# A change to a kernel

A Trainium2 kernel in Tile. Each change is traced through the code before it is run; then its result is given, and at the end why.

## The inputs

From the reference program:

~~~python
D_MODEL = 1024
BATCH = 1
SEQ = 512
DEPTH = 2
N_MIXERS = 2
N_CONV = (DEPTH + 1) // 2
N_ATTN = DEPTH // 2
CONV_WIDTH = 31
N_HEADS = 8
HEAD_DIM = D_MODEL // (2 * N_HEADS)
V_DIM = 2 * HEAD_DIM
Q_BLOCK = 128
NUM_BUCKETS = 32
MAX_EXACT = NUM_BUCKETS // 2
MAX_DISTANCE = 128
D_FF = int(math.ceil(8 * D_MODEL / 3 / 256) * 256)
PLE_DIM = 256
EPS = 1e-6
kernel_name = "hybrid_conformer_diffattn_trunk"
_drawn_inputs = setup_inputs
def setup_inputs(seed: int = 0) -> dict:
    key = jax.random.key(seed)
    ks = iter(jax.random.split(key, 64))
    f32 = jnp.float32
    def nrm(shape, scale):
        return jax.random.normal(next(ks), shape, f32) * scale
    def gain(shape):
        return 1.0 + nrm(shape, 0.05)
    D = D_MODEL
    return {
        "x": nrm((BATCH, SEQ, D), 1.0),
        "p": nrm((DEPTH, BATCH, SEQ, PLE_DIM), 1.0),
        "conv_norm_g": gain((N_CONV, D)),
        "conv_w_pw1": nrm((N_CONV, D, 2 * D), D ** -0.5),
        "conv_b_pw1": nrm((N_CONV, 2 * D), 0.02),
        "conv_dw_w": nrm((N_CONV, CONV_WIDTH, D), CONV_WIDTH ** -0.5),
        "conv_dw_b": nrm((N_CONV, D), 0.02),
        "conv_ln_g": gain((N_CONV, D)),
        "conv_ln_b": nrm((N_CONV, D), 0.02),
        "conv_w_pw2": nrm((N_CONV, D, D), D ** -0.5),
        "conv_b_pw2": nrm((N_CONV, D), 0.02),
        "attn_norm_g": gain((N_ATTN, D)),
        "attn_w_qkv": nrm((N_ATTN, D, 3 * D), D ** -0.5),
        "attn_q_norm_g": gain((N_ATTN, HEAD_DIM)),
        "attn_k_norm_g": gain((N_ATTN, HEAD_DIM)),
        "attn_lambda_q1": nrm((N_ATTN, HEAD_DIM), 0.1),
        "attn_lambda_k1": nrm((N_ATTN, HEAD_DIM), 0.1),
        "attn_lambda_q2": nrm((N_ATTN, HEAD_DIM), 0.1),
        "attn_lambda_k2": nrm((N_ATTN, HEAD_DIM), 0.1),
        "attn_sub_norm_g": gain((N_ATTN, V_DIM)),
        "attn_w_o": nrm((N_ATTN, D, D), D ** -0.5),
        "rel_bias": nrm((NUM_BUCKETS, N_HEADS), 0.5),
        "ffn_norm_g": gain((DEPTH, D)),
        "ffn_w_gate": nrm((DEPTH, D, D_FF), D ** -0.5),
        "ffn_w_up": nrm((DEPTH, D, D_FF), D ** -0.5),
        "ffn_w_down": nrm((DEPTH, D_FF, D), D_FF ** -0.5),
        "ple_norm_g": gain((DEPTH, D)),
        "ple_w_gate": nrm((DEPTH, D, D), D ** -0.5),
        "ple_w_proj": nrm((DEPTH, PLE_DIM, D), PLE_DIM ** -0.5),
    }
def setup_inputs(seed=0):
    import zlib
    import numpy as np
    out = dict(_drawn_inputs(seed))
    spreads = {}
    factors = {'conv_b_pw1': 3.077,
     'conv_ln_b': 3.371,
     'attn_q_norm_g': 3.123,
     'attn_k_norm_g': 3.233,
     'attn_lambda_k1': 2.939,
     'attn_lambda_k2': 4.573,
     'attn_sub_norm_g': 2.749,
     'ple_norm_g': 5.69}
    for name, (base, spread) in spreads.items():
        noise = np.random.default_rng([zlib.crc32(name.encode()), seed]).standard_normal(out[name].shape)
        drawn = base * np.exp(spread * noise) if base else spread * noise
        out[name] = __import__('jax').numpy.asarray(drawn.astype(out[name].dtype))
    for name, factor in factors.items():
        out[name] = (out[name] * factor).astype(out[name].dtype)
    return out
~~~

## The kernel

This version passes the check below.

~~~python
import math
from functools import partial
from contextlib import ExitStack, nullcontext
import numpy as np
import concourse.bass as bass
import concourse.tile as tile
from concourse import mybir
from concourse._compat import with_exitstack
from concourse.masks import make_identity
F32 = mybir.dt.float32
F32R = mybir.dt.float32r
AF = mybir.ActivationFunctionType
ALU = mybir.AluOpType
AX = mybir.AxisListType
PSUM = bass.MemoryType.PSUM
DRAM = bass.MemoryType.DRAM
P = 128
S = 512
D = 1024
NC = D // P
NH = 8
DH = 64
KW = 31
DFF = 2816
FC = DFF // P
PARTS = [(0, 8), (8, 8), (16, 6)]
EPS = 1e-6
LAMBDA_INIT = 0.8 - 0.6 * math.exp(-0.3 * 1)
NEG = -1.0e30
RW = 640
VEC = {}
_at = 0
for _n, _c in (
    ("conv_g", 8), ("b_pw1", 16), ("dw_b", 8), ("ln_g", 8), ("ln_b", 8), ("b_pw2", 8),
    ("attn_g", 8), ("ffn_g0", 8), ("ffn_g1", 8), ("ple_g0", 8), ("ple_g1", 8),
    ("sub_g", 1), ("q_g", 1), ("k_g", 1),
):
    VEC[_n] = (_at, _c)
    _at += _c
NV = _at
SHIFT = 1
WARM = 9
ALONE = (7,)
CUTS = 2
PE_TAPS = (0, 0, 0, 0, 0, 0, 0, 8)
POOL_TAPS = (10, 0, 11, 0, 11, 0, 0, 8)
PHASED = (1, 3, 5, 6)
NPH = 4
FG = P // NPH
LAGS = (KW + NPH - 2) // NPH + 1
LEAD = LAGS - 1
TAPS = []
for _c in range(NC):
    if _c in PHASED:
        TAPS += [(_c, g, m) for g in range(NPH) for m in (0, 4)] + [(_c, None, LAGS - 1)]
    else:
        TAPS += [(_c, j) for j in range(0, PE_TAPS[_c], 4)]
KDUP = "G"
HALVES = slice(0, DH), slice(DH, P)
LT = 2
LA = 3
SQ_ACT = True
PACK = True
E1 = True
GLO = 1
H2 = S // 2
LATE = {1: [(f"A{i}", 1, 2) for i in (0, 1, 2, 3)], 6: [(f"A{i}", 1, 2) for i in (4, 5, 6, 7)], 7: [(f"A{i}", 1, 2) for i in (8, 9, 10, 11)]}
WT = [("wth", 2, 2), ("wth", 2, 2), ("wtl", 2, 2), ("wtl", 2, 2)]
SPACE = (
    ({3: [("C0", 2, 4)] * 2, 4: [("C1", 2, 4)] * 2, 2: [("C2", 2, 4)] * 2, 5: WT, **LATE}, "C5", ("C3", "C3")),
    ({3: [("C0", 2, 4)] * 2, 4: [("C1", 2, 4)] * 2, 2: [(f"D{i}", 1, 2) for i in (0, 1, 4, 5)], 5: WT, **LATE}, "C5", ("C2", "C3")),
)
PLAIN = ((0, 0), (0, 1))
QKV = (("q", 0, (0, 0, 0, 0)), ("v", 0, (0, 1, 1, 0)), ("q", 1, (1, 1, 2, 2)), ("q", 2, (0, 1, 2, 0)), ("v", 1, (1, 2, 2, 2)), ("q", 3, (0, 2, 0, 1)))
@with_exitstack
def trunk(ctx, tc, xT, pT, wts, diag, dww, vec, rel, onehot, lamv, out):
    nc = tc.nc
    V, A, G, T = nc.vector, nc.scalar, nc.gpsimd, nc.tensor
    pool = ctx.enter_context(tc.tile_pool(name="sb", bufs=1))
    psum = ctx.enter_context(tc.tile_pool(name="ps", bufs=1, space=PSUM))
    dram = ctx.enter_context(tc.tile_pool(name="dr", bufs=1, space=DRAM))
    uid = [0]
    def sb(shape, tag, bufs, dt=F32):
        uid[0] += 1
        return pool.tile(shape, dt, tag=tag, name=f"{tag}_{uid[0]}", bufs=bufs)
    def ps(tag, bufs, shape=(P, S)):
        uid[0] += 1
        return psum.tile(list(shape), F32, tag=tag, name=f"{tag}_{uid[0]}", bufs=bufs)
    mm = lambda: ps("mm", 4)
    sc = lambda: ps("sc", 2)
    tp = lambda: ps("tp", 2)
    wk = lambda dt=F32, shape=(P, S): sb(list(shape), "wk", 4, dt)
    big = lambda dt=F32, shape=(P, S): sb(list(shape), "big", 5, dt)
    f = lambda ap: ap.bitcast(F32)
    vt = sb([P, 480], "vec", 1)[:, :NV]
    nc.scalar.dma_start(vt, vec)
    def col(name, i=0):
        a, _ = VEC[name]
        return vt[:, a + i : a + i + 1]
    ident = sb([P, P], "ident", 1)
    make_identity(nc, ident)
    ones_r = sb([P, P], "ones", 1, F32R)
    ones = f(ones_r)
    mhalf = sb([P, 2 * P], "mhalf", 1)[:, :8]
    V.memset(mhalf, -0.5)
    t = wk()[:, 0:P]
    V.memset(t, 1.0)
    V.tensor_copy(ones_r, t)
    t = tp()
    for k in range(WARM):
        T.matmul(t[:, 0:P], ident, ones, start=True, stop=True)
    wnext = [0]
    loaded = [None]
    def weight(n=1024, pieces=1, between=(), eng=V, after=None):
        i = wnext[0]
        wnext[0] += 1
        raw = sb([P, 1024], "wraw", 2)
        hi = sb([P, 1024], "whi", 4, F32R)
        lo = sb([P, 1024], "wlo", 4, F32R)
        for k in range(pieces):
            cut = slice(k * n // pieces, (k + 1) * n // pieces)
            loaded[0] = nc.sync.dma_start(raw[:, cut], wts[i, :, cut])
            if k < len(between):
                between[k]()
            A.copy(hi[:, cut], raw[:, cut])
            with tc.issue_after(after.ins) if after else nullcontext():
                eng.tensor_tensor(lo[:, cut], raw[:, cut], f(hi[:, cut]), ALU.subtract)
        return hi, lo
    def mm3(acc, a, b, first, last):
        (ah, al), (bh, bl) = a, b
        T.matmul(acc, al, bh, start=first, stop=False)
        T.matmul(acc, ah, bl, start=False, stop=False)
        return T.matmul(acc, ah, bh, start=False, stop=last)
    def wpart(w, k):
        return tuple(t[:, k * P : (k + 1) * P] for t in w)
    def both(t):
        return t[:, 0], t[:, 1]
    h = [sb([P, S], f"h{c}", 1) for c in range(NC)]
    def split_scaled(src, scale, hi, lo):
        A.activation(hi, src, AF.Copy, scale=scale)
        V.scalar_tensor_tensor(lo, src, scale, f(hi), ALU.mult, ALU.subtract)
    class Norm:
        def __init__(self, g, acc_engine=None):
            self.g, self.u, self.acc = g, [], sb([P, S], "acc", 1)
            self.eng = acc_engine or G
        def chunk(self, c):
            hi = sb([P, S], f"A{2 * c}", 1, F32R)
            lo = sb([P, S], f"A{2 * c + 1}", 1, F32R)
            split_scaled(h[c], col(self.g, c), hi, lo)
            self.u.append((hi, lo))
            if c == 0:
                A.activation(self.acc, h[c], AF.Square)
            else:
                sq = wk()
                self.square = A.activation(sq, h[c], AF.Square)
                self.last = self.eng.tensor_tensor(self.acc, self.acc, sq, ALU.add)
        def columns(self):
            t = tp()
            for b in range(4):
                T.matmul(t[:, b : b + 1], self.acc[:, b * P : (b + 1) * P], ones[:, 0:1], start=True, stop=True)
            return rsqrt_cols(t[:, 0:4], 4, 1.0 / D)
        def diagonal(self):
            self.dg = diagonal(self.columns())
        def rows(self):
            r = sb([P, S], "rb", 1)
            A.copy(r, spread(self.dg))
            return r
    last_v = [None]
    last_pow = [None]
    def rsqrt_cols(src, n, inv):
        v = sb([P, P // 2], "v8", 2)[:, :8]
        last_v[0] = V.tensor_scalar(v[:, :n], src, inv, EPS, ALU.mult, ALU.add)
        r = sb([P, P // 2], "r8", 2)[:, :8]
        last_pow[0] = G.tensor_tensor(r[:, :n], v[:, :n], mhalf[:, :n], ALU.pow)
        return r[:, :n]
    def diagonal(r):
        dg = wk()
        V.tensor_tensor(
            dg.rearrange("p (b t) -> p b t", b=4),
            ident.unsqueeze(1).to_broadcast([P, 4, P]),
            r.unsqueeze(2).to_broadcast([P, 4, P]),
            ALU.mult,
        )
        return dg
    def spread(dg):
        t = tp()
        T.matmul(t, ones, dg, start=True, stop=True)
        return t
    norm = Norm("conv_g")
    def load(c):
        return lambda: nc.sync.dma_start(h[c], xT[c])
    w0 = weight(pieces=2, between=(load(0),))
    norm.chunk(0)
    w1 = weight(pieces=2, between=(load(1), load(2)))
    pair_loads = [loaded[0]]
    pairs = [(w1, w0)]
    for c in range(3, NC):
        load(c)()
    dwt = sb([P, NC * KW], "C4", 2)
    nc.sync.dma_start(dwt, dww)
    for c in range(1, NC):
        norm.chunk(c)
    def pfeatures(layer, parts):
        for k, (hi, lo) in enumerate(parts):
            raw = sb([P, 1024], "wraw", 2)[:, :S]
            nc.sync.dma_start(raw, pT[layer, :, k * S : (k + 1) * S])
            A.copy(hi, raw)
            (G if layer == 0 else V).tensor_tensor(lo, raw, f(hi), ALU.subtract)
        return parts
    ph = pfeatures(0, [(sb([P, S], t, 2, F32R), sb([P, S], t, 2, F32R)) for t in ("wth", "wtl")])
    last_product = [None]
    def project(ph, m, w, o, step=lambda: None):
        acc = mm()
        for k in range(2):
            last_product[0] = mm3(acc, wpart(w, 2 * (m % 4) + k), ph[k], k == 0, k == 1)
            step()
        A.copy(o, acc)
        return o
    y = []
    PAD = KW - 1
    ups = {}
    accs = {}
    last_tap = [None]
    rb = None
    def half(w):
        acc = mm()
        for k in range(NC):
            mm3(acc, wpart(w, k), norm.u[k], k == 0, k == NC - 1)
        return acc
    def wt(c, j):
        return dwt[:, c * KW + j : c * KW + j + 1]
    def after_weights(c):
        return tc.issue_after(pair_loads[c].ins)
    def pe_taps(c):
        acc = accs[c] = sc() if c < NC - 2 else mm()
        if c in PHASED:
            return phased_taps(c, acc)
        for j in range(PE_TAPS[c]):
            if j % 4 == 0:
                n = min(4, PE_TAPS[c] - j)
                dg = sb([P, 4, P], f"D{2 + j // 4}", 1)
                with after_weights(c):
                    nc.sync.dma_start(dg[:, :n], diag[TAPS.index((c, j)), :, :n])
            last_tap[0] = T.matmul(
                acc, dg[:, j % 4], ups[c][:, j : j + S], start=(j == 0), stop=(j == PE_TAPS[c] - 1)
            )
    def phased_in(c, src):
        d = dram.tile([P, S], F32, tag=f"pi{c}", name=f"pi{c}")
        nc.sync.dma_start(d, src)
        xs = ups[c] = sb([P, NPH, LEAD + P], "C1", 2)
        G.memset(xs[:, :, :LEAD], 0.0)
        for i in range(NPH):
            nc.sync.dma_start(
                xs[i * FG : (i + 1) * FG, :, LEAD:],
                bass.AP(d.tensor, d.offset + i * P, [[S, FG], [FG * S, NPH], [1, P]]),
            )
    def phased_mats(c):
        i = TAPS.index((c, 0, 0))
        mats, k = [], 0
        for g in range(NPH):
            if g < 2:
                two = []
                for m in range(2):
                    two.append(sb([P, 4, P], f"D{(i + k) % 6}", 1))
                    nc.sync.dma_start(two[m], diag[i + 2 * g + m])
                    k += 1
            else:
                both_ = sb([P, 2, 4, P], "C5", 2)
                two = both_[:, 0], both_[:, 1]
                for m in range(2):
                    nc.sync.dma_start(two[m], diag[i + 2 * g + m])
            mats.append(two)
            if g == 0:
                last = sb([P, 4, P], f"D{(i + k) % 6}", 1)
                nc.sync.dma_start(last, diag[i + 2 * NPH])
                k += 1
        return mats, last
    def phased_taps(c, acc):
        with after_weights(c):
            mats, last = phased_mats(c)
        for g in range(NPH):
            for m in range(LAGS):
                w = last[:, g] if m == LAGS - 1 else mats[g][m // 4][:, m % 4]
                last_tap[0] = T.matmul(
                    acc[:, g * P : (g + 1) * P], w, ups[c][:, g, LEAD - m : LEAD - m + P],
                    start=(m == 0), stop=(m == LAGS - 1),
                )
    def phased_out(c):
        o = big()
        A.copy(o, accs[c])
        d = dram.tile([P, S], F32, tag=f"po{c}", name=f"po{c}")
        nc.scalar.dma_start(d, o)
        both_ = sb([P, 2, S], f"B{c}", 1)
        for g in range(NPH):
            nc.sync.dma_start(
                both_[g * FG : (g + 1) * FG, 1].rearrange("p (r n) -> p r n", r=NPH),
                bass.AP(d.tensor, d.offset + g * P, [[S, FG], [FG * S, NPH], [1, P]]),
            )
        tok = "p (n r) -> p n r"
        V.scalar_tensor_tensor(
            both_[:, 0].rearrange(tok, r=NPH), both_[:, 1].rearrange("p (r n) -> p n r", r=NPH), col("dw_b", c),
            shrow.rearrange(tok, r=NPH), ALU.add, ALU.add,
        )
        y.append(both_[:, 0])
    def other_taps(c):
        if c in PHASED:
            return phased_out(c)
        up, acc = ups[c], accs[c]
        tap = lambda j: up[:, j : j + S]
        a, b = PE_TAPS[c], PE_TAPS[c] + POOL_TAPS[c]
        pacc = wk()
        for j in range(a, b):
            if j == a:
                A.activation(pacc, tap(j), AF.Identity, scale=wt(c, j), bias=col("dw_b", c))
            else:
                pr = sb([P, S], f"C{2 + j % 2}", 2)
                A.activation(pr, tap(j), AF.Copy, scale=wt(c, j))
                G.tensor_tensor(pacc, pacc, pr, ALU.add)
        yc = sb([P, 2, S], f"B{c}", 1)
        if c == 0:
            sums["acc"] = yc[:, 1]
        yc = yc[:, 0]
        alone = c in ALONE
        sum_ = sc() if alone else acc
        if c == 0:
            V.tensor_scalar(sum_, tap(b), wt(c, b), None, ALU.mult)
        else:
            V.scalar_tensor_tensor(sum_, tap(b), wt(c, b), shrow, ALU.mult, ALU.add)
        for j in range(b + 1, KW):
            V.scalar_tensor_tensor(sum_, tap(j), wt(c, j), sum_, ALU.mult, ALU.add)
        V.tensor_tensor(yc, sum_, pacc, ALU.add)
        if alone:
            last_add[0] = V.tensor_tensor(yc, acc, yc, ALU.add)
        y.append(yc)
    shrow = sb([P, S], "shrow", 1)
    sums = {}
    macc = sb([P, S], "acc", 1)
    last_moment = [None]
    last_add = [None]
    def moments(c):
        if c == 0:
            t = tp()
            T.matmul(t, ones, y[0], start=True, stop=True)
            A.activation(shrow, t, AF.Copy, scale=-1.0 / P)
            V.scalar_tensor_tensor(y[0], t, -1.0 / P, y[0], ALU.mult, ALU.add)
            A.activation(sums["acc"], y[0], AF.Square)
            return
        sq = sums["sq"] = wk()
        A.activation(sq, y[c], AF.Square)
        if c == NC - 1:
            return
        eng = G if c < NC - 2 else V
        eng.tensor_tensor(sums["acc"], sums["acc"], sq, ALU.add)
        if c > 1:
            eng.tensor_tensor(macc, y[1] if c == 2 else macc, y[c], ALU.add)
    def add_moments(a, b, first, last):
        for k in range(8):
            src = (b if k < 4 else a)[:, k % 4 * P : (k % 4 + 1) * P]
            last_moment[0] = T.matmul(sums["cols"][:, k : k + 1], src, ones[:, 0:1], start=first and k == 0, stop=last and k == 7)
        T.matmul(sums["mean"], ones, a, start=first, stop=last)
    for c in range(NC):
        wa, wg = pairs[c]
        if c == 0:
            pg = half(wg)
            norm.diagonal()
            pa = half(wa)
            rb = norm.rows()
        if c + 1 < NC:
            pairs.append((weight(), weight())[::-1])
            pair_loads.append(loaded[0])
        if c > 0:
            pg = half(wg)
            if c - 1 not in PHASED:
                pe_taps(c - 1)
            pa = half(wa)
            if c - 1 in PHASED:
                pe_taps(c - 1)
        tg, ta = big(), big()
        V.tensor_tensor(tg, pg, rb, ALU.mult)
        gated = A.activation(tg, tg, AF.Sigmoid, bias=col("b_pw1", 8 + c))
        if c == NC - 1:
            with tc.issue_after(gated.ins):
                A.activation(sb([P, 8], "lam", 1), vt[:, :8], AF.Silu)
        V.tensor_tensor(ta, pa, rb, ALU.mult)
        if c in PHASED:
            up = big()
            phases, tok = "p (r n) -> p n r", "p (n r) -> p n r"
            V.scalar_tensor_tensor(
                up.rearrange(phases, r=NPH), ta.rearrange(tok, r=NPH), col("b_pw1", c),
                tg.rearrange(tok, r=NPH), ALU.add, ALU.mult,
            )
            phased_in(c, up)
        else:
            up = ups[c] = sb([P, S + PAD], "C0", 2)
            G.memset(up[:, :PAD], 0.0)
            V.scalar_tensor_tensor(up[:, PAD:], ta, col("b_pw1", c), tg, ALU.add, ALU.mult)
        if c > 0:
            other_taps(c - 1)
        if c == 1:
            moments(0)
        elif c > 3:
            moments(c - 3)
    pe_taps(NC - 1)
    other_taps(NC - 1)
    for c in range(NC - 3, NC):
        moments(c)
    pp = []
    def factor(after):
        m = len(pp)
        if m < 6:
            o = sb([P, S], f"D{m}", 1)
        elif m == 6:
            pw.append(sb([P, 2, S], "C4", 2))
            o = pw[2][:, 0]
        else:
            o = pw[2][:, 1]
        with tc.issue_after(after[0].ins):
            pp.append(project(ph, m, pw[m // 4], o))
    pw = [weight(), weight()]
    sums["mean"], sums["cols"] = tp(), tp()[:, 0:8]
    for _ in range(4):
        factor(last_tap)
    with tc.issue_after(last_product[0].ins):
        add_moments(y[NC - 1], sums["sq"], True, False)
        add_moments(macc, sums["acc"], False, True)
    for _ in range(2):
        factor(last_moment)
    vs = sb([P, P // 2], "v8", 2)[:, :8]
    V.tensor_scalar(vs, sums["cols"], 1.0 / D, None, ALU.mult)
    V.tensor_tensor(vs[:, 4:8], vs[:, 4:8], vs[:, 4:8], ALU.mult)
    V.tensor_tensor(vs[:, 0:4], vs[:, 0:4], vs[:, 4:8], ALU.subtract)
    r = rsqrt_cols(vs[:, 0:4], 4, 1.0)
    dg = wk()
    for b in range(4):
        A.activation(dg[:, b * P : (b + 1) * P], ident, AF.Copy, scale=r[:, b : b + 1])
    lrow = tp()
    with tc.issue_after(last_product[0].ins):
        last_product[0] = T.matmul(lrow, ones, dg, start=True, stop=True)
    for _ in range(2):
        factor(last_product)
    with tc.issue_after(last_pow[0].ins):
        drow = wk()
        A.mul(drow, sums["mean"], -1.0 / D)
        for c in range(NC):
            if c < 3:
                V.scalar_tensor_tensor(y[c], sums["mean"], -1.0 / D, y[c], ALU.mult, ALU.add)
            else:
                G.tensor_tensor(y[c], y[c], drow, ALU.add)
    z = []
    scaled = []
    with tc.manual_schedule(engines={V.engine, A.engine}):
        for c in range(NC + 2):
            if c < NC:
                scaled.append(V.tensor_tensor(y[c], y[c], lrow, ALU.mult))
                A.activation(y[c], y[c], AF.Silu, scale=col("ln_g", c), bias=col("ln_b", c))
                z.append((sb([P, S], f"A{2 * c}", 1, F32R), sb([P, S], f"A{2 * c + 1}", 1, F32R)))
                A.copy(z[c][0], y[c])
            if c >= 2:
                V.tensor_tensor(z[c - 2][1], y[c - 2], f(z[c - 2][0]), ALU.subtract)
    def linear(n_in, src, consume, group0=1, before=None, after=None, first=(None,) * 3):
        m = 0
        while m < NC:
            g = group0 if m == 0 else 1
            ws = [weight(n_in * P, after=first[i] if m == 0 else None) for i in range(g)]
            accs = [mm() for _ in range(g)]
            for k in range(n_in):
                if before:
                    before(k)
                for w_, a_ in zip(ws, accs):
                    mm3(a_, wpart(w_, k), src[k], k == 0, k == n_in - 1)
                    if after:
                        after()
            for i in range(g):
                consume(m + i, accs[i])
            m += g
    norm = Norm("ffn_g0")
    def add_conv(m, acc):
        V.scalar_tensor_tensor(h[m], acc, col("b_pw2", m), h[m], ALU.add, ALU.add)
        norm.chunk(m)
    linear(NC, z, add_conv, 3, first=(None, last_add[0], scaled[1]))
    def ffn(norm, after, space):
        homes, rtags, dtags = space
        rb = None
        def home(t, n, size):
            if size == 4:
                w = sb([P, 4, H2], t, n, F32R)
                return [w[:, 0:2], w[:, 2:4]]
            return [sb([P, 2, H2], t, n, F32R)]
        def combinations():
            us = []
            for c in range(NC):
                if c % 2 == 0:
                    us.append(sb([P, 2, S], f"B{4 + c // 2}", 1))
                V.scalar_tensor_tensor(us[c // 2][:, c % 2], h[c], col(norm.g, c), rb, ALU.mult, ALU.mult)
            part = lambda k, t: [us[2 * k + j][:, :, t * H2 : (t + 1) * H2] for j in range(2)]
            b11, b12, b21, b22 = part(0, 0), part(0, 1), part(1, 0), part(1, 1)
            made = {}
            for name, x, y, op in (
                (3, b22, b12, ALU.subtract), (4, b11, b21, ALU.subtract), (2, b11, None, None), (5, b22, None, None),
                (1, b11, b22, ALU.add), (6, b11, b12, ALU.add), (7, b21, b22, ALU.add),
            ):
                places = [home(*t) for t in homes[name]]
                his, los = places[: len(places) // 2], places[len(places) // 2 :]
                his, los = [t for p in his for t in p], [t for p in los for t in p]
                for j in range(2):
                    t = x[j]
                    if y:
                        t = wk(F32, (P, 2, H2))
                        G.tensor_tensor(t, x[j], y[j], op)
                    A.copy(his[j], t)
                    V.tensor_tensor(los[j], t, f(his[j]), ALU.subtract)
                made[name] = [(his[k // 2][:, k % 2], los[k // 2][:, k % 2]) for k in range(4)]
            return made
        turn = [0]
        def two_parts(raw):
            n = raw.shape[-1]
            hi = sb([P, 1024], "whi", 4, F32R)[:, :n]
            lo = sb([P, 1024], "wlo", 4, F32R)[:, :n]
            A.copy(hi, raw)
            V.tensor_tensor(lo, raw, f(hi), ALU.subtract)
            return [tuple(t[:, j : j + S] for t in (hi, lo)) for j in range(0, n, S)]
        def operands(i):
            turn[0] += 1
            r1 = sb([P, 1024], "wraw", 2)
            nc.sync.dma_start(r1, wts[i])
            r2 = sb([P, 1024], rtags, 2)
            nc.sync.dma_start(r2, wts[i + 2])
            nc.gpsimd.dma_start(r2[:, :S], wts[i + 2, :, S:], accum_op=ALU.add)
            d = sb([P, 1024], dtags[turn[0] % 2], 2)
            G.tensor_tensor(d[:, :S], r1[:, :S], r2[:, S:], ALU.subtract)
            G.tensor_tensor(d[:, S:], r1[:, :S], r1[:, S:], ALU.add)
            w = {}
            (w[3],) = two_parts(r1[:, :S])
            nc.gpsimd.dma_start(r1, wts[i + 2], accum_op=ALU.add)
            w[2], w[4] = two_parts(r2)
            w[1], w[5] = two_parts(d)
            w[6], w[7] = two_parts(r1)
            return w
        def swapped(t):
            return bass.AP(t.tensor, t.offset + H2, [list(t.ap[0]), [-H2, 2], [1, H2]])
        def halves(t):
            return t.rearrange("p (a s) -> p a s", a=2)
        def strassen(i, b):
            w = operands(i)
            def product(acc, name):
                for k in range(4):
                    mm3(acc, wpart(w[name], k), b[name][k], k == 0, k == 3)
            vp, qp, mp, xp = mm(), mm(), tp(), sc()
            product(vp[:, H2:], 3)
            product(vp[:, :H2], 4)
            o1, o2 = big(), wk()
            A.copy(o2, vp)
            product(qp[:, H2:], 2)
            product(qp[:, :H2], 5)
            V.tensor_tensor(halves(o2), swapped(qp), halves(o2), ALU.subtract)
            product(mp[:, :H2], 1)
            A.copy(o1[:, :H2], mp[:, :H2])
            A.mul(o1[:, H2:], mp[:, :H2], -1.0)
            V.tensor_tensor(o1, vp, o1, ALU.add)
            V.tensor_tensor(o1, o1, qp, ALU.subtract)
            product(xp[:, H2:], 6)
            product(xp[:, :H2], 7)
            V.tensor_tensor(o1, xp, o1, ALU.add)
            return o1, o2
        comb = None
        for at, (f0, n) in enumerate(PARTS):
            hid = []
            for pair in range(n // 2):
                hi, lo = (sb([P, 2, S], f"B{2 * pair + k}", 1, F32R) for k in range(2))
                for k in range(2):
                    hid.append((hi[:, k], lo[:, k]))
                if (at, pair) in PLAIN:
                    for i in range(2):
                        wg, wu = weight(), weight()
                        pg, pu = mm(), mm()
                        for k in range(NC):
                            mm3(pg, wpart(wg, k), norm.u[k], k == 0, k == NC - 1)
                        if rb is None:
                            norm.diagonal()
                        for k in range(NC):
                            mm3(pu, wpart(wu, k), norm.u[k], k == 0, k == NC - 1)
                        if rb is None:
                            rb = norm.rows()
                        tg, tu = big(), big()
                        V.tensor_tensor(tg, pg, rb, ALU.mult)
                        A.activation(tg, tg, AF.Silu)
                        V.tensor_tensor(tu, pu, rb, ALU.mult)
                        V.tensor_tensor(tu, tu, tg, ALU.mult)
                        A.copy(hi[:, i], tu)
                        V.tensor_tensor(lo[:, i], tu, f(hi[:, i]), ALU.subtract)
                    continue
                if comb is None:
                    comb = combinations()
                i = wnext[0]
                wnext[0] += 4
                gs = strassen(i, comb)
                for t in gs:
                    A.activation(t, t, AF.Silu)
                us = strassen(i + 1, comb)
                for o, (t, g) in enumerate(zip(us, gs)):
                    V.tensor_tensor(t, t, g, ALU.mult)
                    step = H2 - S if o else H2 + S
                    hs, ls = (bass.AP(x.tensor, x.offset + (S if o else 0), [list(x.ap[0]), [step, 2], [1, H2]]) for x in (hi, lo))
                    A.copy(hs, halves(t))
                    V.tensor_tensor(ls, halves(t), f(hs), ALU.subtract)
            def add(m, acc):
                V.tensor_tensor(h[m], acc, h[m], ALU.add)
                if at == len(PARTS) - 1:
                    after.chunk(m)
            linear(n, hid, add, 2)
    def ple(norm, pp, after, last_cuts=1):
        def sums(m, cuts=1):
            w = weight()
            for i in range(cuts):
                cut = slice(i * S // cuts, (i + 1) * S // cuts)
                acc = mm()[:, cut]
                for k in range(NC):
                    mm3(acc, wpart(w, k), tuple(t[:, cut] for t in norm.u[k]), k == 0, k == NC - 1)
                yield m, acc, cut
        def gate(m, acc, cut):
            t = big()[:, cut]
            V.tensor_tensor(t, acc, rb[:, cut], ALU.mult)
            A.activation(t, t, AF.Sigmoid)
            V.tensor_tensor(t, t, pp[m][:, cut], ALU.mult)
            V.tensor_tensor(h[m][:, cut], h[m][:, cut], t, ALU.add)
            after(m, cut)
        first = list(sums(0))
        norm.diagonal()
        second = list(sums(1))
        rb = norm.rows()
        for part in first + second:
            gate(*part)
        for m in range(2, NC):
            for part in sums(m, last_cuts if m == NC - 1 else 1):
                gate(*part)
    n2 = Norm("ple_g0")
    ffn(norm, n2, SPACE[0])
    norm = Norm("attn_g")
    ple(n2, pp, lambda m, cut: norm.chunk(m))
    rl = sb([33, NH], "big", 5)
    V.memset(rl, 1.0)
    oh = sb([33, RW], "C0", 2)
    with tc.issue_after(n2.square.ins):
        nc.scalar.dma_start(rl[0:32, :], rel)
        nc.scalar.dma_start(oh, onehot)
    brow = sb([NH, RW], "C1", 2)
    for k in range(2):
        t = tp()
        T.matmul(t[0:NH, 0 : RW // 2], rl, oh[:, k * (RW // 2) : (k + 1) * (RW // 2)], start=True, stop=True)
        V.tensor_copy(brow[:, k * (RW // 2) : (k + 1) * (RW // 2)], t[0:NH, 0 : RW // 2])
    scr = dram.tile([NH, RW], F32, tag="scr", name="scr")
    nc.scalar.dma_start(scr, brow)
    def bias(hd):
        b = sb([P, S], "bias", 2)
        nc.scalar.dma_start(b, bass.AP(scr.tensor, scr.offset + hd * RW, [[1, P], [1, S]]))
        return b
    lv = wk(F32, (P, 4, DH))
    nc.scalar.dma_start(lv, bass.AP(lamv.tensor, lamv.offset, [[0, P], [DH, 4], [1, DH]]))
    V.tensor_tensor(lv[:, 0:2], lv[:, 0:2], lv[:, 2:4], ALU.mult)
    lam = sb([P, 8], "lam", 1)
    V.tensor_reduce(out=lam[:, 0:2], in_=lv[:, 0:2], op=ALU.add, axis=AX.X)
    A.activation(lam[:, 0:2], lam[:, 0:2], AF.Exp)
    V.tensor_tensor(lam[:, 2:3], lam[:, 1:2], lam[:, 0:1], ALU.subtract)
    V.tensor_scalar(lam[:, 3:4], lam[:, 2:3], -LAMBDA_INIT, None, ALU.add)
    mlam = lam[:, 3:4]
    gains = lam[:, 4:6]
    V.tensor_scalar(gains[:, 0:1], col("q_g"), float(DH) ** -0.5, None, ALU.mult)
    V.tensor_scalar(gains[:, 1:2], col("sub_g"), 1.0 - LAMBDA_INIT, None, ALU.mult)
    u = norm.u
    rcol = [None]
    def slab(n=0):
        ws = [weight(eng=G if i < n else V) for i in range(4)]
        return [
            tuple(t[:, j * S : (j + 1) * S] for t in ws[k])
            for k in range(4)
            for j in range(2)
        ]
    def tokens(ws, tb, between=()):
        acc = mm()
        for k in range(NC):
            a = tuple(t[:, tb * P : (tb + 1) * P] for t in u[k])
            mm3(acc, a, ws[k], k == 0, k == NC - 1)
            if k < len(between) and between[k]:
                between[k]()
        if rcol[0] is None:
            r = sb([P, 4], "rcol", 1)
            V.tensor_copy(r, norm.columns())
            rcol[0] = r
        return acc, rcol[0][:, tb : tb + 1]
    val = {}
    def values(s, ws, tb, between):
        acc, r = tokens(ws, tb, between)
        vt_ = sb([P, 4, 2, P], f"B{4 * s + tb}", 1, F32R)
        a3 = acc.rearrange("p (h d) -> p h d", h=4)
        A.activation(vt_[:, :, 0, :], a3, AF.Copy, scale=r)
        V.scalar_tensor_tensor(vt_[:, :, 1, :], a3, r, f(vt_[:, :, 0, :]), ALU.mult, ALU.subtract)
        for i in range(4):
            val[4 * s + i, tb] = vt_[:, i].rearrange("p a d -> p (a d)")
    qk = {}
    def unit(pair, ws, tb, between):
        if tb == 0:
            qk[pair] = [sb([P, 2, S], f"C{i}", 2, F32R) for i in range(6)]
            for c in range(2):
                with tc.issue_after(n2.last.ins):
                    G.memset(f(qk[pair][4 + c][HALVES[1 - c]]), 0.0)
        acc, r = tokens(ws, tb, between)
        q = big()
        A.activation(q, acc, AF.Copy, scale=r)
        sq = wk()
        if SQ_ACT:
            A.activation(sq, acc, AF.Square, scale=r)
        else:
            G.tensor_tensor(sq, q, q, ALU.mult)
        ss = sb([P, P // 2], "v8", 2)[:, :8]
        V.tensor_reduce(out=ss, in_=sq.rearrange("p (g d) -> p g d", g=8), op=ALU.add, axis=AX.X)
        rs = rsqrt_cols(ss, 8, 1.0 / DH)
        q3 = q.rearrange("p (g d) -> p g d", g=8)
        G.tensor_tensor(q3, q3, rs.unsqueeze(2).to_broadcast([P, 8, DH]), ALU.mult)
        return pair, tb, q
    def unit_end(pair, tb, q):
        t = tp()
        for i in range(4):
            T.transpose(t[:, i * P : (i + 1) * P], q[:, i * P : (i + 1) * P], ident)
        t4 = t.rearrange("p (h c t) -> p h c t", h=2, c=2)
        cut = slice(tb * P, (tb + 1) * P)
        qs, ks, kl = qk[pair][0:2], qk[pair][2:4], qk[pair][4:6]
        qg, kg = gains[:, 0:1], col("k_g")
        for c in range(2):
            own, other = HALVES[c], HALVES[1 - c]
            A.activation(qs[c][own, :, cut], t4[own, :, 0], AF.Copy, scale=qg[own])
            A.activation(ks[c][own, :, cut], t4[own, :, 1], AF.Copy, scale=kg[own])
            if KDUP == "A":
                A.activation(ks[c][other, :, cut], t4[own, :, 1], AF.Copy, scale=kg[own])
            else:
                G.tensor_copy(ks[c][other, :, cut], f(ks[c][own, :, cut]))
        for c in range(2):
            own, other = HALVES[c], HALVES[1 - c]
            V.scalar_tensor_tensor(
                qs[c][other, :, cut], t4[own, :, 0], qg[own], f(qs[c][own, :, cut]), ALU.mult, ALU.subtract)
            V.scalar_tensor_tensor(
                kl[c][own, :, cut], t4[own, :, 1], kg[own], f(ks[c][own, :, cut]), ALU.mult, ALU.subtract)
    biases = {}
    stats = {}
    state = {}
    def stage_s(hd, qb):
        if qb == 0:
            biases[hd] = bias(hd)
        b = biases[hd]
        n = (qb + 1) * P
        brev = bass.AP(b.tensor, b.offset + (S - 1) - (S - n), [list(b.ap[0]), [-1, n]])
        qs, ks, kl = qk[hd // 2][0:2], qk[hd // 2][2:4], qk[hd // 2][4:6]
        i = hd % 2
        if qb == 0:
            stats[hd] = sb([P, 4, 6], "st", 2)
        es, st = [], stats[hd][:, qb]
        for c in range(2):
            cut = slice(qb * P, (qb + 1) * P)
            if not PACK or n > S // 2:
                acc = sc()
            elif c == 0:
                both = sc()
                acc = both[:, : S // 2]
            else:
                acc = both[:, S // 2 :]
            T.matmul(acc[:, :n], qs[c][:, i, cut], ks[c][:, i, 0:n], start=True, stop=False)
            T.matmul(acc[:, :n], qs[c][:, i, cut], kl[c][:, i, 0:n], start=False, stop=True)
            e = sb([P, S], ("acc", "rb")[qb % 2], 1) if c and E1 else big()
            V.tensor_tensor_reduce(
                out=e[:, :n], in0=acc[:, :n], in1=brev, scale=-1.0, scalar=3.0e38,
                op0=ALU.add, op1=ALU.min, accum_out=st[:, c : c + 1],
            )
            A.activation(e[:, :n], e[:, :n], AF.Exp, scale=-1.0, bias=st[:, c : c + 1], accum_out=st[:, 2 + c : 3 + c])
            es.append(e)
        V.reciprocal(st[:, 4:5], st[:, 3:4])
        V.scalar_tensor_tensor(st[:, 5:6], st[:, 4:5], mlam, st[:, 2:3], ALU.mult, ALU.mult)
        V.scalar_tensor_tensor(es[0][:, :n], es[1][:, :n], st[:, 5:6], es[0][:, :n], ALU.mult, ALU.add)
        state[hd, qb] = es[0]
    def stage_t(hd, qb):
        w_ = state[hd, qb]
        n = (qb + 1) * P
        t = tp()
        for k in range(qb + 1):
            T.transpose(t[:, k * P : (k + 1) * P], w_[:, k * P : (k + 1) * P], ident)
        hi, lo = sb([P, S], "wth", 2, F32R), sb([P, S], "wtl", 2, F32R)
        A.copy(hi[:, :n], t[:, :n])
        V.tensor_tensor(lo[:, :n], t[:, :n], f(hi[:, :n]), ALU.subtract)
        state[hd, qb] = hi, lo
    oacc = {}
    osb = {}
    def stage_a(hd, qb):
        if qb % 2 == 0:
            oacc[hd, qb // 2] = mm()
        o = oacc[hd, qb // 2][:, (qb % 2) * 2 * P : (qb % 2 + 1) * 2 * P]
        hi, lo = state[hd, qb]
        for k in range(qb + 1):
            cut = slice(k * P, (k + 1) * P)
            T.matmul(o, hi[:, cut], val[hd, k], start=(k == 0), stop=False)
            T.matmul(o[:, 0:P], lo[:, cut], val[hd, k][:, 0:P], start=False, stop=(k == qb))
        if qb % 2 == 1:
            if qb == 1:
                osb[hd] = sb([P, S], f"D{hd % 6}", 1)
            half = osb[hd][:, (qb // 2) * 2 * P : (qb // 2 + 1) * 2 * P].rearrange("p (a d) -> p a d", a=2)
            t4 = oacc[hd, qb // 2].rearrange("p (a c d) -> p a c d", a=2, c=2)
            A.copy(half, t4[:, :, 1])
            V.tensor_tensor(half, t4[:, :, 0], half, ALU.add)
        if qb == 3:
            o_ = osb[hd]
            sq = wk()
            A.activation(sq, o_, AF.Square)
            ss = sb([P, P // 2], "v8", 2)[:, :8]
            V.tensor_reduce(out=ss[:, 0:4], in_=sq.rearrange("p (g d) -> p g d", g=4), op=ALU.add, axis=AX.X)
            r0 = sb([P, 4], "r0", 1)
            V.reciprocal(r0, stats[hd][:, :, 2])
            V.tensor_tensor(ss[:, 0:4], ss[:, 0:4], r0, ALU.mult)
            V.tensor_tensor(ss[:, 0:4], ss[:, 0:4], r0, ALU.mult)
            rs = rsqrt_cols(ss[:, 0:4], 4, 1.0 / P)
            V.tensor_tensor(rs, rs, r0, ALU.mult)
            o3 = o_.rearrange("p (g d) -> p g d", g=4)
            G.tensor_tensor(o3, o3, rs.unsqueeze(2).to_broadcast([P, 4, P]), ALU.mult)
    ot = {}
    def stage_o(hd):
        t = tp()
        for i in range(4):
            T.transpose(t[:, i * P : (i + 1) * P], osb[hd][:, i * P : (i + 1) * P], ident)
        hi = sb([P, S], f"A{2 * hd}", 1, F32R)
        lo = sb([P, S], f"A{2 * hd + 1}", 1, F32R)
        split_scaled(t, gains[:, 1:2], hi, lo)
        ot[hd] = (hi, lo)
    todo = [(hd, qb) for hd in range(NH) for qb in range(4)]
    stages = []
    for n in range(len(todo) + LA):
        for stage, at in ((stage_s, n), (stage_t, n - LT), (stage_a, n - LA)):
            if 0 <= at < len(todo):
                stages.append((n, partial(stage, *todo[at])))
    def take(n):
        got, stages[:n] = [s for _, s in stages[:n]], []
        return got
    waiting = None
    for what, at, pace in QKV:
        ws = slab(GLO if at > 0 else 0)
        for tb in range(4):
            between = take(3 * pace[tb])
            between += [None] * (6 - len(between))
            if waiting:
                between.append(partial(unit_end, *waiting))
                waiting = None
            if what == "v":
                values(at, ws, tb, between)
            else:
                waiting = unit(at, ws, tb, between)
    unit_end(*waiting)
    done = [0]
    def step():
        if stages:
            n, s = stages.pop(0)
            s()
        else:
            n = 99
        while done[0] < NH and (n - LA - 3) // 4 > done[0]:
            stage_o(done[0])
            done[0] += 1
    ph = pfeatures(1, [both(sb([P, 2, S], t, 2, F32R)) for t in ("C0", "C1")])
    pp = []
    for m in range(NC):
        if m % 4 == 0:
            w = weight()
        step()
        if m < 2:
            o = sb([P, S], f"D{m + 2}", 1)
        elif m % 2 == 0:
            o2 = sb([P, 2, S], f"C{m // 2 + 1}", 2)
            o = o2[:, 0]
        else:
            o = o2[:, 1]
        pp.append(project(ph, m, w, o, step))
    def heads_until(k):
        while done[0] <= k:
            step()
    norm = Norm("ffn_g1")
    def add_attn(m, acc):
        V.tensor_tensor(h[m], acc, h[m], ALU.add)
        norm.chunk(m)
    linear(NC, ot, add_attn, 2, heads_until, step)
    n2 = Norm("ple_g1")
    ffn(norm, n2, SPACE[1])
    def store(m, cut):
        nc.sync.dma_start(out[m][:, cut], h[m][:, cut])
    ple(n2, pp, store, CUTS)
def _stationary(w):
    k, n = w.shape
    return w.reshape(k // P, P, n // P, P).transpose(2, 1, 0, 3).reshape(n // P, P, k)
def _moving(w):
    return w.reshape(4, 2, P, S).transpose(0, 2, 1, 3).reshape(4, P, 2 * S)
def _onehot():
    i = np.arange(RW)
    n = i - (P - 1)
    m = np.maximum(n, 1).astype(np.float32)
    large = 16 + (np.log(m / np.float32(16)) / np.float32(math.log(8)) * np.float32(16)).astype(np.int32)
    b = np.where(n < 16, np.maximum(n, 0), np.minimum(large, 31))
    oh = np.zeros((33, RW), np.float32)
    keep = n >= 0
    oh[b[keep], i[keep]] = 1.0
    oh[32, ~keep] = NEG
    return oh
def _layout(a):
    def pad(t):
        return np.concatenate([t, np.zeros(t.shape[:2] + (1024 - t.shape[2],), t.dtype)], 2) if t.shape[2] < 1024 else t
    tiles = []
    pw1 = _stationary(a["conv_w_pw1"][0])
    for c in range(NC):
        tiles += [pw1[8 + c], pw1[c]]
    def proj(i):
        t = _stationary(a["ple_w_proj"][i])
        return [t[4 * j : 4 * j + 4].transpose(1, 0, 2).reshape(P, 1024) for j in range(2)]
    def ffn(i):
        g, u = _stationary(a["ffn_w_gate"][i]), _stationary(a["ffn_w_up"][i])
        r = []
        for f0, n in PARTS:
            for c in range(f0, f0 + n):
                r += [g[c], u[c]]
            r += list(pad(_stationary(a["ffn_w_down"][i][f0 * P : (f0 + n) * P])))
        return r
    tiles += proj(0)
    tiles += list(_stationary(a["conv_w_pw2"][0]))
    tiles += ffn(0)
    tiles += list(_stationary(a["ple_w_gate"][0]))
    qkv = a["attn_w_qkv"][0]
    for what, at, _ in QKV:
        if what == "v":
            slab = qkv[:, 2 * D + at * S : 2 * D + (at + 1) * S]
        else:
            cols = []
            for hd in (2 * at, 2 * at + 1):
                cols += [qkv[:, hd * P : (hd + 1) * P], qkv[:, D + hd * P : D + (hd + 1) * P]]
            slab = np.concatenate(cols, 1)
        tiles += list(_moving(slab))
    tiles += proj(1)
    tiles += list(_stationary(a["attn_w_o"][0]))
    tiles += ffn(1)
    tiles += list(_stationary(a["ple_w_gate"][1]))
    dw = a["conv_dw_w"][0].reshape(KW, NC, P)
    diag = np.zeros((len(TAPS), P, 4, P), dw.dtype)
    f = np.arange(FG)
    for i, (c, *at) in enumerate(TAPS):
        if c not in PHASED:
            for k in range(min(4, PE_TAPS[c] - at[0])):
                diag[i, np.arange(P), k, np.arange(P)] = dw[at[0] + k, c]
            continue
        g0, m0 = at
        for k in range(4):
            g, m = (k, m0) if g0 is None else (g0, m0 + k)
            for a_ in range(NPH):
                for b_ in range(NPH):
                    lag = NPH * m + b_ - a_
                    if 0 <= lag < KW:
                        diag[i, a_ * FG + f, k, b_ * FG + f] = dw[KW - 1 - lag, c, g * FG + f]
    def chunks(v):
        return v.reshape(-1, P).T
    vecs = {
        "conv_g": a["conv_norm_g"][0], "b_pw1": a["conv_b_pw1"][0], "dw_b": a["conv_dw_b"][0],
        "ln_g": a["conv_ln_g"][0], "ln_b": a["conv_ln_b"][0], "b_pw2": a["conv_b_pw2"][0],
        "attn_g": a["attn_norm_g"][0], "ffn_g0": a["ffn_norm_g"][0], "ffn_g1": a["ffn_norm_g"][1],
        "ple_g0": a["ple_norm_g"][0], "ple_g1": a["ple_norm_g"][1], "sub_g": a["attn_sub_norm_g"][0],
        "q_g": np.tile(a["attn_q_norm_g"][0], 2), "k_g": np.tile(a["attn_k_norm_g"][0], 2),
    }
    cols = [chunks(vecs[n]) for n in VEC]
    return {
        "xT": a["x"][0].T.reshape(NC, P, S),
        "pT": a["p"][:, 0].transpose(0, 2, 1).reshape(2, 2, P, S).transpose(0, 2, 1, 3).reshape(2, P, 2 * S),
        "wts": np.stack(tiles),
        "diag": diag,
        "dww": dw.transpose(2, 1, 0).reshape(P, NC * KW),
        "vec": np.concatenate(cols, 1),
        "rel": a["rel_bias"],
        "onehot": _onehot(),
        "lamv": np.stack([a[f"attn_lambda_{n}"][0] for n in ("q1", "q2", "k1", "k2")]),
    }
def kernel(**inputs):
    import concourse.bacc as bacc
    from concourse.bass_utils import run_bass_kernel_spmd
    arrays = {k: np.ascontiguousarray(v) for k, v in _layout({k: np.asarray(v) for k, v in inputs.items()}).items()}
    nc = bacc.Bacc("TRN2", target_bir_lowering=False, num_devices=1, dynamic_dma_scratch_size=2048)
    ins = {
        k: nc.dram_tensor(f"in_{k}", v.shape, mybir.dt.from_np(v.dtype), kind="ExternalInput").ap()
        for k, v in arrays.items()
    }
    out = nc.dram_tensor("out_t", (NC, P, S), F32, kind="ExternalOutput").ap()
    with tile.TileContext(nc, schedule_with_timeline_sim=True) as tc:
        trunk(tc, *ins.values(), out)
    r = run_bass_kernel_spmd(nc, [{f"in_{k}": v for k, v in arrays.items()}], core_ids=[0])
    got = np.asarray(r.results[0]["out_t"])
    return np.ascontiguousarray(got.reshape(D, S).T)[None]
~~~

## The check

Each version is built for the chip and then run in the instruction-level simulator with its race detector on. The run must end, and the outputs must be finite and agree with the reference within bounds. A version can fail by a data race, a semaphore race, a deadlock, NaN or inf, wrong values, a read of memory that it has not written, or a refusal by the build. The simulator fills memory that was never written with NaN and refuses most reads of bytes that still belong to an earlier tile. Tile gives a tile its slot at its first write; tiles of one tag take their slots in the order in which the code first writes them, while other ready work may be reordered; a deadlock over slots is found when the kernel is built.

## Change 1, to the kernel above

~~~diff
--- before.py
+++ after.py
@@ -67,10 +67,10 @@
 LATE = {1: [(f"A{i}", 1, 2) for i in (0, 1, 2, 3)], 6: [(f"A{i}", 1, 2) for i in (4, 5, 6, 7)], 7: [(f"A{i}", 1, 2) for i in (8, 9, 10, 11)]}
 WT = [("wth", 2, 2), ("wth", 2, 2), ("wtl", 2, 2), ("wtl", 2, 2)]
 SPACE = (
-    ({3: [("C0", 2, 4)] * 2, 4: [("C1", 2, 4)] * 2, 2: [("C2", 2, 4)] * 2, 5: WT, **LATE}, "C5", ("C3", "C3")),
-    ({3: [("C0", 2, 4)] * 2, 4: [("C1", 2, 4)] * 2, 2: [(f"D{i}", 1, 2) for i in (0, 1, 4, 5)], 5: WT, **LATE}, "C5", ("C2", "C3")),
+    ({3: [("C0", 2, 4)] * 2, 4: [("C1", 2, 4)] * 2, 2: [("C2", 2, 4)] * 2, 5: WT, **LATE}, "C5", ("C3", "C3"), ("C3", "C3", "C5", "C5")),
+    ({3: [("C0", 2, 4)] * 2, 4: [("C1", 2, 4)] * 2, 2: [(f"D{i}", 1, 2) for i in (0, 1, 4, 5)], 5: WT, **LATE}, "C5", ("C2", "C3"), ("C2", "C3", "C5", "C5")),
 )
-PLAIN = ((0, 0), (0, 1))
+PLAIN = ((0,0),(0,1),(0,2))
 QKV = (("q", 0, (0, 0, 0, 0)), ("v", 0, (0, 1, 1, 0)), ("q", 1, (1, 1, 2, 2)), ("q", 2, (0, 1, 2, 0)), ("v", 1, (1, 2, 2, 2)), ("q", 3, (0, 2, 0, 1)))
 @with_exitstack
 def trunk(ctx, tc, xT, pT, wts, diag, dww, vec, rel, onehot, lamv, out):
@@ -479,7 +479,7 @@
         norm.chunk(m)
     linear(NC, z, add_conv, 3, first=(None, last_add[0], scaled[1]))
     def ffn(norm, after, space):
-        homes, rtags, dtags = space
+        homes, rtags, dtags, utags = space
         rb = None
         def home(t, n, size):
             if size == 4:
@@ -490,7 +490,7 @@
             us = []
             for c in range(NC):
                 if c % 2 == 0:
-                    us.append(sb([P, 2, S], f"B{4 + c // 2}", 1))
+                    us.append(sb([P, 2, S], utags[c // 2], 2))
                 V.scalar_tensor_tensor(us[c // 2][:, c % 2], h[c], col(norm.g, c), rb, ALU.mult, ALU.mult)
             part = lambda k, t: [us[2 * k + j][:, :, t * H2 : (t + 1) * H2] for j in range(2)]
             b11, b12, b21, b22 = part(0, 0), part(0, 1), part(1, 0), part(1, 1)
@@ -521,7 +521,7 @@
             return [tuple(t[:, j : j + S] for t in (hi, lo)) for j in range(0, n, S)]
         def operands(i):
             turn[0] += 1
-            r1 = sb([P, 1024], "wraw", 2)
+            r1 = sb([P, 1024], "C4" if turn[0] % 3 == 0 else "wraw", 2)
             nc.sync.dma_start(r1, wts[i])
             r2 = sb([P, 1024], rtags, 2)
             nc.sync.dma_start(r2, wts[i + 2])
~~~

### Trace

1. The hunks.
- `SPACE` gains `utags`: ("C3","C3","C5","C5") for layer 0, ("C2","C3","C5","C5") for layer 1. `PLAIN` gains (0,2).
- `ffn` unpacks `utags`.
- The four `us` tiles [P,2,S] move from B4..B7 to `utags`, bufs 2.
- `r1` in `operands` takes tag "C4" (2 slots) on every third turn, otherwise "wraw".

2. Weight order. A plain pair calls `weight()` four times, and a Strassen pair does `wnext[0] += 4`. Both consume g,u,g,u from `_layout`, so pair (0,2) turning plain keeps every index.

3. `PLAIN`. Pair 2 now writes B4 and B5 as `hi`/`lo` before `combinations()`. This no longer collides with `us`, which has left the B tags. Pair 3 allocates B6 and B7, first written after its Strassen calls. The LATE homes A0..A11 need `norm.u` released; its last readers are pair 2's matmuls, all earlier in the code. At that point `rb` is set, from pair 0.

4. Sizes. Each `us` tile is 2×512×4 = 4096 B per partition. C2 and C3 already hold [P,1024] `d` tiles, C5 holds `r2`, and C4 holds `sb([P, 2, S], "C4", 2)`. All are 4096 B with bufs 2, so no tag grows.

5. Layer 0 slots. us0 and us1 take both C3 slots, us2 and us3 both C5 slots. Earlier C3 tenants (`pr`) and C5 tenants (`both_` matrices) are released in the convolution. The `us` readers are the seven combinations, whose homes are C0, C1, C2, wth/wtl and A. C0 (`up`), C1 (`xs`), C2 (`pr`) and wth/wtl (`ph`) are all released by then. Do `r2` (C5) or `d` (C3) block something that `us` needs? They follow `us` in tag order, and the combinations read only `us` and `wk`, so `us` is released without them.

6. One queue subtlety: the `r2` DMA on sync waits for a C5 slot. The combinations need no sync DMA, so this closes no cycle.

7. Layer 0, C4. Does `r1` fit? The tenants are `dwt`, released after the taps, and `pw[2]`, which holds pp[6] and pp[7] until `ple` gates m=6,7 after the FFN. One slot remains. Strassen pairs number 1+4+3 = 8, giving turns 1..16, and C4 is used at turns 3, 6, 9, 12, 15. Each `r1` is released by `two_parts(r1)` in its own turn, so one slot serves them in sequence.

8. Layer 1, which slots does `pp` hold? m=0,1 take D2 and D3. `f"C{m // 2 + 1}"` gives m=2,3 → C2, m=4,5 → C3, m=6,7 → C4, one slot each, live through the FFN. The other slot of each last held `qk[3]` tiles (C0..C5), released after the final `stage_s`. So C2, C3 and C4 each have one free slot, and C5 has two.
- us0 takes the free C2 slot, us1 the free C3 slot, us2 and us3 take C5.
- Homes: C0×2 and C1×2 (`ph` released after the projections), D0, D1, D4, D5 (`osb` released at `stage_o`), wth/wtl, and A. None is C2 or C3, so `us` drains.
- `d` then alternates C3 and C2 in the free slot, after us1 and us0 are released.
- `r1` uses the free C4 slot at turns 3..15; `turn` is reset per `ffn` call.

9. Within `operands` at turn 3. `r1` is written by the sync DMA, read by two G ops and by `two_parts(r1[:, :S])`. It is then accumulated by `nc.gpsimd.dma_start(r1, wts[i + 2], accum_op=ALU.add)` and read by the last `two_parts`. The Trainium skill, DMA: Bandwidth & Descriptors, requires an accumulating DMA to wait for other accesses of its bytes. Tile's dependences among `r1`'s own accesses follow the tile, not the tag, so the same waits are generated between them. The plain DMA fully writes `r1` before any read. The whi/wlo use per turn stays at four tiles each.

10. dtypes. `us`, `r1` and `d` are F32 tiles in tags that also hold F32R tiles. The new `us` tiles are written by V and read by G, A and V, never by a matmul, so no float32r operand rule is touched. All eight halves `us[c // 2][:, c % 2]` are written before `part` reads them.

11. PSUM. The extra plain pair takes two more pg/pu pairs from mm (4 slots), each released by V multiplies into `big`. No new bank is shared.

12. Weighing. No fault was found. The riskiest new access is layer 1's `us` in C2 and C3 and `r1` in C4, each beside a live `pp` tile. It is closed by `o2 = sb([P, 2, S], f"C{m // 2 + 1}", 2)`, which holds only one of two slots, and by homes that avoid those tags. A slot deadlock from reordering is the residual risk. The forecast is a pass.

Verdict before the run: it passes the check (chance of passing: 85 in 100).

### Result

The version passed the check.

## Why change 1 passed

A near version deadlocked:

~~~text
DeadlockException: Deadlock detected!
Tile C4_579_3188 (needed by I-3189, InstDMACopy from kernel.py::525) is waiting for a slot of tag 'C4' of pool 'sb' (bufs=2); all of that tag's slots are held by C4_271_1385, C4_526_2810.
Tile C5_544_2936 (needed by I-2937, InstDMACopy from kernel.py::527) is waiting for a slot of tag 'C5' of pool 'sb' (bufs=2); all of that tag's slots are held by C5_476_2426, C5_527_2812.
Tile B4_422_2218 (needed by I-2219, InstTensorScalarPtr from kernel.py::494) is waiting for a slot of tag 'B4' of pool 'sb' (bufs=1); all of that tag's slots are held by B4_398_2074.
[cut]
~~~

From that version to this one:

~~~diff
--- before.py
+++ after.py
@@ -68,8 +68,8 @@
 WT = [("wth", 2, 2), ("wth", 2, 2), ("wtl", 2, 2), ("wtl", 2, 2)]
 SPACE = (
-    ({3: [("C0", 2, 4)] * 2, 4: [("C1", 2, 4)] * 2, 2: [("C2", 2, 4)] * 2, 5: WT, **LATE}, "C5", ("C3", "C3")),
-    ({3: [("C0", 2, 4)] * 2, 4: [("C1", 2, 4)] * 2, 2: [(f"D{i}", 1, 2) for i in (0, 1, 4, 5)], 5: WT, **LATE}, "C5", ("C2", "C3")),
+    ({3: [("C0", 2, 4)] * 2, 4: [("C1", 2, 4)] * 2, 2: [("C2", 2, 4)] * 2, 5: WT, **LATE}, "C5", ("C3", "C3"), ("C3", "C3", "C5", "C5")),
+    ({3: [("C0", 2, 4)] * 2, 4: [("C1", 2, 4)] * 2, 2: [(f"D{i}", 1, 2) for i in (0, 1, 4, 5)], 5: WT, **LATE}, "C5", ("C2", "C3"), ("C2", "C3", "C5", "C5")),
 )
-PLAIN = ((0, 0), (0, 1), (0, 2))
+PLAIN = ((0,0),(0,1),(0,2))
 QKV = (("q", 0, (0, 0, 0, 0)), ("v", 0, (0, 1, 1, 0)), ("q", 1, (1, 1, 2, 2)), ("q", 2, (0, 1, 2, 0)), ("v", 1, (1, 2, 2, 2)), ("q", 3, (0, 2, 0, 1)))
 @with_exitstack
@@ -480,5 +480,5 @@
     linear(NC, z, add_conv, 3, first=(None, last_add[0], scaled[1]))
     def ffn(norm, after, space):
-        homes, rtags, dtags = space
+        homes, rtags, dtags, utags = space
         rb = None
         def home(t, n, size):
@@ -491,5 +491,5 @@
             for c in range(NC):
                 if c % 2 == 0:
-                    us.append(sb([P, 2, S], f"B{4 + c // 2}", 1))
+                    us.append(sb([P, 2, S], utags[c // 2], 2))
                 V.scalar_tensor_tensor(us[c // 2][:, c % 2], h[c], col(norm.g, c), rb, ALU.mult, ALU.mult)
             part = lambda k, t: [us[2 * k + j][:, :, t * H2 : (t + 1) * H2] for j in range(2)]
~~~

The easiest break was tag B4. With (0,2) in `PLAIN`, pair 2 allocates `sb([P, 2, S], f"B{2 * pair + k}", 1, F32R)`, which takes B4 and B5 with one slot each. These `hid` tiles are read by `linear(n, hid, add, 2)`, whose sums also need pair 3.

In the near version pair 3 called `combinations()`, which allocated `us` with `f"B{4 + c // 2}"` and one slot. The first `us` tile waited for B4. B4 is freed only after `linear`, `linear` needs pair 3's Strassen products, and those need `us`. The message shows this: `B4_422_2218`, needed by I-2219, waits on `B4_398_2074`, which is pair 2's `hi`. The `uid` count agrees: after 398 come pair 2's `lo`, its 20 weight, `mm` and `big` tiles and pair 3's `hi` and `lo`, so 422 is the first `us` tile. The C4 and C5 waits are likely later `r1` and `r2` loads stuck behind that cycle.

The rule comes from the code and the message: a tile waits until a slot of its tag is released. The original kernel was safe because its plain pairs used only B0..B3.

The line that keeps this version right is `us.append(sb([P, 2, S], utags[c // 2], 2))`. Layer 0 uses both slots of C3 and both of C5. Layer 1 uses the C2 and C3 slots beside `pp`, and both of C5. The readers of `us` need none of those slots. The near version's deadlock was found at build, so no program reached a chip.

The trace in hindsight. Step 3 decided it: pair 2 takes B4 and B5, and `us` "has left the B tags". The near version's B4 wait confirms that this was the real risk. Steps 5, 7 and 8 closed the new tags. The recount agrees: 8 Strassen pairs, 16 turns, C4 at turns 3, 6, 9, 12 and 15. One clause of step 5 is false: the combinations read more than `us` and `wk`, since `V.tensor_tensor(los[j], t, f(his[j]), ALU.subtract)` reads back their own `his` tiles. Those homes avoid the tags of `us`, so the step's conclusion stands. The pass settles step 12's doubt about a slot deadlock from reordering, for this build.

To carry over. When a change makes a loop allocate more single-slot tiles before a helper runs, list the tags those tiles hold until their last reader. Check that the helper takes no such tag if that reader depends on the helper's output.
